# A change to a kernel

A Trainium2 kernel in raw Bass. Each change is traced through the code before it is run; then its result is given, and at the end why.

## The inputs

From the reference program:

~~~python
D_MODEL = 1024
BATCH = 1
SEQ = 1024
DEPTH = 2
DEC_BATCH = 8
DEC_SEQ = 8
PAST_LEN = 8192
PAGE_SIZE = 128
N_MIXERS = 2
N_POOL_LAYERS = (DEPTH + 1) // 2
N_GLA_LAYERS = DEPTH // 2
EXPAND = 2
D_INNER = EXPAND * D_MODEL
POOL_WINDOWS = (2, 4, 8, 16)
N_POOL_GROUPS = len(POOL_WINDOWS)
POOL_GROUP = D_INNER // N_POOL_GROUPS
POOL_BUF = max(POOL_WINDOWS) - 1
GLA_HEADS = 4
GLA_DK = D_MODEL // 2
GLA_DV = D_INNER
GLA_HK = GLA_DK // GLA_HEADS
GLA_HV = GLA_DV // GLA_HEADS
GLA_RANK = 16
GLA_GATE_NORM = 16.0
GLA_CHUNK = 32
GLA_IN = 2 * GLA_DK + 2 * GLA_DV + GLA_RANK
EPS = 1e-6
F32 = jnp.float32
kernel_name = 'hybrid_pool_gla_adaln_step'
_drawn_inputs = setup_inputs
def setup_inputs(seed: int = 0) -> dict:
    key = jax.random.key(seed)
    ks = jax.random.split(key, 20)
    nrm = lambda k, s, sc: jax.random.normal(k, s, F32) * sc
    return {
        'x_prompt': nrm(ks[0], (BATCH, SEQ, D_MODEL), 1.0),
        'x_sample': nrm(ks[1], (DEC_BATCH, DEC_SEQ, D_MODEL), 1.0),
        'c_prompt': nrm(ks[2], (BATCH, D_MODEL), 1.0),
        'c_sample': nrm(ks[3], (DEC_BATCH, D_MODEL), 1.0),
        'state_pool': nrm(ks[4], (N_POOL_LAYERS, DEC_BATCH, POOL_BUF, D_INNER), 1.0),
        'state_gla': nrm(ks[5], (N_GLA_LAYERS, DEC_BATCH, GLA_HEADS, GLA_HK, GLA_HV), 1.0),
        'ada_w': nrm(ks[6], (DEPTH, D_MODEL, 3 * D_MODEL), 0.5 * D_MODEL ** -0.5),
        'ada_b': nrm(ks[7], (DEPTH, 3 * D_MODEL), 0.02),
        'norm_g': 1.0 + nrm(ks[8], (DEPTH, D_MODEL), 0.02),
        'pool_w_in': nrm(ks[9], (N_POOL_LAYERS, D_MODEL, 2 * D_INNER), D_MODEL ** -0.5),
        'pool_w_grp': nrm(ks[10], (N_POOL_LAYERS, N_POOL_GROUPS, POOL_GROUP, POOL_GROUP), POOL_GROUP ** -0.5),
        'pool_scale': 1.0 + nrm(ks[11], (N_POOL_LAYERS, D_INNER), 0.02),
        'pool_w_out': nrm(ks[12], (N_POOL_LAYERS, D_INNER, D_MODEL), D_INNER ** -0.5),
        'gla_w_in': nrm(ks[13], (N_GLA_LAYERS, D_MODEL, GLA_IN), D_MODEL ** -0.5),
        'gla_w_gate_up': nrm(ks[14], (N_GLA_LAYERS, GLA_RANK, GLA_DK), GLA_RANK ** -0.5),
        'gla_b_gate': nrm(ks[15], (N_GLA_LAYERS, GLA_DK), 0.1),
        'gla_norm_g': 1.0 + nrm(ks[16], (N_GLA_LAYERS, GLA_DV), 0.02),
        'gla_w_out': nrm(ks[17], (N_GLA_LAYERS, GLA_DV, D_MODEL), GLA_DV ** -0.5),
        'final_g': 1.0 + nrm(ks[18], (D_MODEL,), 0.02),
    }
def setup_inputs(seed=0):
    import zlib
    import numpy as np
    out = dict(_drawn_inputs(seed))
    spreads = {}
    factors = {'pool_scale': 8.0, 'gla_norm_g': 8.0, 'final_g': 2.896}
    for name, (base, spread) in spreads.items():
        noise = np.random.default_rng([zlib.crc32(name.encode()), seed]).standard_normal(out[name].shape)
        drawn = base * np.exp(spread * noise) if base else spread * noise
        out[name] = __import__('jax').numpy.asarray(drawn.astype(out[name].dtype))
    for name, factor in factors.items():
        out[name] = (out[name] * factor).astype(out[name].dtype)
    return out
~~~

## The kernel

This version passes the check below. Parts that the changes do not touch are left out, as marked.

~~~python
import concourse.bass as bass
from concourse import mybir
from contextlib import ExitStack
P = 128
D = 1024
DI = 2048
KD = D // P
NG = 4
GW = DI // NG
KG = GW // P
TP = 1024
NB = 8
TS = 8
NS = NB * TS
T = TP + NS
# ... lines 16 to 22 left out
NSUP = TP // SUP
EPS = 1e-6
NC_ = 1 + NB
NT = [(0, 364), (364, 362), (726, 362)]
N2P = TP - NT[2][0]
# ... lines 28 to 40 left out
        self.unit, self.slot, self.names, self.after = {}, {}, [], []
        self.set, self.place, self.in_set = [], [], [0, 0]
# ... lines 43 to 53 left out
def trunk(nc, x_prompt, x_sample, c_prompt, c_sample, state_pool, state_gla, ada_w, ada_b, norm_g,
# ... lines 55 to 57 left out
    f32, f32r, i8 = mybir.dt.float32, mybir.dt.float32r, mybir.dt.int8
    ACT, ALU = mybir.ActivationFunctionType, mybir.AluOpType
    ds = bass.ds
    PP, GP = Plan(POOL_PLAN), Plan(GLA_PLAN)
    ctx = ExitStack()
    with ctx:
        def sb(name, shape, dt=f32, stack=ctx):
            return stack.enter_context(nc.sbuf_tensor(name, shape, dt))
# ... lines 66 to 78 stand in the diff
        xT = sb("xT", [P, KD, T])
        oT = sb("oT", [P, KG, T])
        stage = sb("stage", [P, 2, 1024])
# ... lines 82 to 88 stand in the diff
        hist = sb("hist", [NB * BUF, 2, P], stack=early)
# ... lines 90 to 95 stand in the diff
        w_gl_hi = sb("w_gl_hi", [P, KD, RANK], f32r, stack=low_rank)
        w_gl_lo = sb("w_gl_lo", [P, KD, RANK], f32r, stack=low_rank)
        low_rank.close()
        S = sb("S", [P, GW])
        qd = sb("qd", [P, SUP])
        qs = sb("qs", [P, SUP])
# ... lines 102 to 109 stand in the diff
        start = ExitStack()
        ada0_parts = sb("ada0", [P, 4, KG * T], stack=start)
        ada0 = [ada0_parts[:, i, 0:KD * 512].rearrange("p (k n) -> p k n", k=KD) for i in (0, 2, 1, 3)]
        start.close()
        end = ExitStack()
        y_rows = sb("y_rows", [P, NSUP + 1, D], stack=end)
        g_rows = sb("g_rows", [P, D], stack=end)
        squares = sb("squares", [P, D], stack=end)
        y_sum = sb("y_sum", [P, NSUP + 1], stack=end)
        y_rms = sb("y_rms", [P, NSUP + 1], stack=end)
        end.close()
        h_hi = sb("h_hi", [P, KD, T], f32r)
        h_lo = sb("h_lo", [P, KD, T], f32r)
        heads = ExitStack()
        qT = sb("qT", [P, T], stack=heads)
        kT = sb("kT", [P, T], stack=heads)
        L = sb("L", [P, T], stack=heads)
        Kp = sb("Kp", [P, 4, SUP], stack=heads)
# ... lines 128 to 135 stand in the diff
        start.close()
        between = ExitStack()
        sq_all = sb("sq_all", [P, KD, T], stack=between)
        between.close()
        a_hi = sb("a_hi", [P, KG, T], f32r)
# ... lines 141 to 147 stand in the diff
        rms_diag = G[:, 0:T]
        rms_row = G[:, 0:T]
        sqx = [PQ[:, i * 364:(i + 1) * 364] for i in range(4)]
        ht = [PQ[:, (4 + i) * 364:(5 + i) * 364] for i in range(2)]
        hto = [PQ[:, 6 * 364:7 * 364], G[:, KD * NS:KD * NS + 364]]
        hs = G[:, 0:KD * NS].rearrange("p (k t) -> p k t", k=KD)
        xrow = [G[:, 0:D], PQ[:, 0:D], PQ[:, 1300:1300 + D], SZ[:, 0:D], stage[:, 0, :]] + \
               [oT[:, i, 0:D] for i in range(KG)]
        rstd = SZ
# ... lines 157 to 163 stand in the diff
        psX = ctx.enter_context(nc.psum_tensor("psX", [P, 2, 512], f32))
        X = [psX[:, i, :] for i in range(2)]
        ps_y = [psA[:, 0:2, :], psB[:, 0:2, :], psX[:, :, :]]
        def sem(name):
            return ctx.enter_context(nc.semaphore(name))
# ... lines 169 to 182 left out
        chain_v, chain_a, chain_p = sem("chain_v"), sem("chain_a"), sem("chain_p")
# ... lines 184 to 208 left out
        smp_att, smp_attr, smp_kT, ksm_ready = sem("smp_att"), sem("smp_attr"), sem("smp_kT"), sem("ksm_ready")
        s0_loaded = [sem(f"s0_loaded{i}") for i in range(4)]
        s0_stored = [sem(f"s0_stored{i}") for i in range(4)]
        s0_ready, smp_upd = sem("s0_ready"), sem("smp_upd")
        S_stored = sem("S_stored")
        smp_o_done, smp_o_evac, smp_ksT = sem("smp_o_done"), sem("smp_o_evac"), sem("smp_ksT")
# ... lines 215 to 227 left out
        def split_slot(lay, plan, eng, g, j):
# ... lines 229 to 231 left out
            nc.scalar.activation(w_hi[:, j % 2, :], stage[:, j % 2, :], ACT.Copy).then_inc(lay.hi_done, 1)
        def lo_slots(lay, plan, eng, g, j):
            eng.wait_ge(lay.hi_done, g * plan.slots + j + 1)
            nc.gpsimd.tensor_tensor(w_lo[:, j % 2, :], stage[:, j % 2, :], w_hi[:, j % 2, :].bitcast(f32),
                                    ALU.subtract).then_inc(lay.lo_done, 1)
# ... lines 237 to 279 left out
        def h_vector(dve, r, mod, before):
            def low(i):
# ... lines 282 to 284 left out
                nc.vector.scalar_tensor_tensor(
                    out=h_lo[:, k, n0:n0 + w], in0=ht[(i // 2) % 2][:, 0:w], scalar=mod[:, k, 0:1],
                    in1=h_hi[:, k, n0:n0 + w].bitcast(f32), op0=ALU.add, op1=ALU.subtract).then_inc(h_ready, 1)
            def scaled_x(i):
# ... lines 289 to 292 left out
                nc.vector.scalar_tensor_tensor(
                    out=(hto if k % 2 else ht)[(i // 2) % 2][:, 0:w], in0=xT[:, k, n0:n0 + w],
                    scalar=mod[:, 8 + k, 0:1], in1=rstd[:, n0:n0 + w], op0=ALU.mult, op1=ALU.mult).then_inc(ht_ready, 1)
            for i in range(0, 24, 2):
                if i in before:
                    before[i]()
                if i == 16:
# ... lines 300 to 304 left out
                    nc.vector.tensor_tensor(h4, x_s, r_s, ALU.mult).then_inc(hs_ready, 1)
                    dve.wait_ge(hs_ready, 3 * r + 1)
                    nc.vector.tensor_tensor(h4, h4, a_s, ALU.mult).then_inc(hs_ready, 1)
                    dve.wait_ge(hs_ready, 3 * r + 2)
                    nc.vector.tensor_tensor(h4, h4, sh_s, ALU.add).then_inc(hs_ready, 1)
# ... lines 310 to 315 left out
            nc.vector.tensor_tensor(h_lo[:, :, TP:T], hs, h_hi[:, :, TP:T].bitcast(f32),
                                    ALU.subtract).then_inc(h_ready, 1)
        def h_pool(pool, r):
            for i in range(1, 24, 2):
# ... lines 320 to 322 left out
                nc.gpsimd.tensor_tensor(h_lo[:, k, n0:n0 + w], hto[(i // 2) % 2][:, 0:w],
                                        h_hi[:, k, n0:n0 + w].bitcast(f32), ALU.subtract).then_inc(h_odd_ready, 1)
        def h_scalar(act, r, mod, before):
# ... lines 326 to 337 left out
            nc.scalar.activation(h_hi[:, :, TP:T], hs, ACT.Copy).then_inc(hshi_ready, 1)
        def mod_finish(dve, r, mod, k0, k1):
            g_b = vecT[:, V_NG + 8 * r + k0:V_NG + 8 * r + k1].unsqueeze(2).broadcast_to([P, k1 - k0, NC_])
            nc.vector.scalar_tensor_tensor(out=mod[:, 8 + k0:8 + k1, :], in0=mod[:, 8 + k0:8 + k1, :], scalar=1.0,
                                           in1=g_b, op0=ALU.add, op1=ALU.mult).then_inc(mod_ready, 1)
# ... lines 343 to 378 left out
        def add_branch(dve, lay, plan, g, name, mod, chain):
            for half in range(2):
# ... lines 381 to 384 left out
                nc.vector.tensor_tensor(gs_tmp[:].rearrange("p (b t) -> p b t", b=NB),
                                        src[:, 2, N2P:N2P + NS].rearrange("p (b t) -> p b t", b=NB),
                                        mod[:, 16 + m, 1:NC_].unsqueeze(2).broadcast_to([P, NB, TS]),
                                        ALU.mult).then_inc(chain_v, 1)
# ... lines 389 to 395 left out
                nc.vector.tensor_tensor(xT[:, m, TP:T], xT[:, m, TP:T], gs_tmp[:], ALU.add).then_inc(chain_v, 1)
                chain[0] += 1
                dve.wait_ge(chain_v, chain[0])
        def gate_tile(dve, lay, plan, g, i, chain):
            u = plan.unit[f"Z{i}"]
            dve.wait_ge(lay.evac[plan.set[u]], evacs(plan, g, u))
            nc.vector.tensor_tensor(oT[:, i, :], oT[:, i, :], SZ[:], ALU.mult).then_inc(chain_v, 1)
# ... lines 403 to 407 left out
            nc.vector.tensor_tensor(a_lo[:, i, :], oT[:, i, :], a_hi[:, i, :].bitcast(f32),
                                    ALU.subtract).then_inc(lay.act_ready, 1)
            dve.wait_ge(lay.act_ready, g * KG + i + 1)
        def add_head(dve, g, name, chain):
            for half in range(2):
# ... lines 413 to 416 left out
                nc.vector.tensor_tensor(row[:, TP:T].rearrange("p (b t) -> p b t", b=NB),
                                        src[:, 2, N2P:N2P + NS].rearrange("p (b t) -> p b t", b=NB),
                                        mods[1][:, 16 + m, 1:NC_].unsqueeze(2).broadcast_to([P, NB, TS]),
                                        ALU.mult).then_inc(chain_v, 1)
# ... lines 421 to 426 left out
                nc.vector.tensor_tensor(row[:, TP:T], row[:, TP:T], rms_row[:, TP:T], ALU.mult).then_inc(chain_v, 1)
                chain[0] += 1
                dve.wait_ge(chain_v, chain[0])
                nc.vector.tensor_tensor(xT[:, m, :], xT[:, m, :], row, ALU.add).then_inc(L1.evac[GP.set[u]], 1)
# ... lines 431 to 448 left out
        def _(sp):
            sp.dma_start(c_rows[0:1, :], c_prompt).then_inc(c_loaded, 16)
            sp.dma_start(c_rows[1:NC_, :], c_sample).then_inc(c_loaded, 16)
# ... lines 452 to 462 left out
            for i, q in enumerate((0, 2, 1, 3, 4, 5)):
                dst = ada0[i] if i < 4 else ada0_gate[:, i - 4, :, :]
                sp.dma_start(dst, ada_v[0][:, :, q * 512:(q + 1) * 512]).then_inc(ada0_loaded[i], 16)
            sp.dma_start(new_pool_sample[0, :, 0:BUF - TS, :], state_pool[0, :, TS:BUF, :]).then_inc(copied, 16)
            with sp.Fori(0, NG) as g:
                def load(j):
# ... lines 469 to 471 left out
                    dst = stage[:, j % 2, :]
                    if name[0] in "UZ":
                        src = w_in0[:, :, ds(g * GW + (DI if name[0] == "Z" else 0) + i * P, P)]
                        dst = dst.rearrange("p (k n) -> p k n", k=KD)
                    else:
                        src = (w_grp if name[0] == "G" else w_out0)[:, ds(g * KG, KG), i * P:(i + 2) * P]
                        dst = dst.rearrange("p (k n) -> p k n", k=KG)
                    sp.dma_start(dst, src).then_inc(L0.w_loaded[j % 2], 16)
# ... lines 480 to 482 left out
                def load_hist(i):
                    wait_apart(sp, hist_T, g * KG + i + 1)
                    sp.dma_start(hist[:, i % 2, :], hist_v[:, ds(g * GW + i * P, P)]).then_inc(hist_loaded[i % 2], 16)
# ... lines 486 to 501 left out
            with sp.Fori(0, NG) as g:
# ... lines 503 to 515 left out
                def load(j):
                    slot_free(L1, GP, g, j, sp)
                    name = GP.names[j]
                    dst = stage[:, j % 2, :]
                    if name[0] == "O":
                        i = int(name[1])
                        src = w_out1[:, ds(g * KG, KG), i * P:(i + 2) * P]
                        dst = dst.rearrange("p (k n) -> p k n", k=KG)
                    else:
# ... lines 525 to 528 left out
                        dst = dst.rearrange("p (k n) -> p k n", k=KD)
                    sp.dma_start(dst, src).then_inc(L1.w_loaded[j % 2], 16)
# ... lines 531 to 547 left out
            sp.wait_ge(L1.act_ready, KG * NG)
            sp.dma_start(g_rows[:], final_g.unsqueeze(0).broadcast_to([P, D])).then_inc(g_rows_loaded, 16)
            for i in range(4):
                sp.wait_ge(s0_stored[i], 16 * (1 + 2 * NG))
            sp.wait_ge(S_stored, 16 * (1 + NG))
            for s in range(NSUP + 1):
                n = P if s < NSUP else NS
                sp.wait_ge(y_evac, s + 1)
                dst = y_prompt[0, s * P:(s + 1) * P, :] if s < NSUP else y_sample.rearrange("b t n -> (b t) n")
                sp.dma_start(dst, y_rows[0:n, s, :]).then_inc(y_stored, 16)
# ... lines 558 to 560 left out
        def _(pool):
            n = 0
            def link(ins):
                nonlocal n
                n += 1
                ins.then_inc(chain_p, 1)
                pool.wait_ge(chain_p, n)
            link(pool.memset(ident[:], 0.0))
            link(pool.affine_select(out=ident[:], in_=ident[:], compare_op=ALU.not_equal, fill=1.0, base=0,
                                    pattern=[[-1, P]], channel_multiplier=1))
            link(pool.memset(ones[:], 1.0))
# ... lines 572 to 588 stand in the diff
            for g in range(NG):
                w = 2 << g
                link(pool.memset(win_inv[:, g:g + 1], 1.0 / w))
                link(pool.memset(cnt_inv[:, g, :], 1.0 / w))
                for t in range(w - 1):
                    link(pool.memset(cnt_inv[:, g, t:t + 1], 1.0 / (t + 1)))
            link(pool.memset(eps[:], EPS))
# ... lines 596 to 599 left out
            with pool.Fori(0, NG) as g:
                for j in range(PP.slots):
                    lo_slots(L0, PP, pool, g, j)
            n0, w = NT[2]
            pool.wait_ge(x_final, 1)
            for k in range(KD):
                pool.tensor_tensor(sq_all[:, k, n0:n0 + w], xT[:, k, n0:n0 + w], xT[:, k, n0:n0 + w],
                                   ALU.mult).then_inc(sq_last_ready, 1)
            pool.wait_ge(wgl_hi, 1)
            pool.tensor_tensor(w_gl_lo[:], w_gl[:], w_gl_hi[:].bitcast(f32), ALU.subtract).then_inc(wgl_lo, 1)
# ... lines 610 to 612 left out
            with pool.Fori(0, NG) as g:
# ... lines 614 to 623 left out
                def square_sum(s):
# ... lines 625 to 627 left out
                    pool.tensor_tensor(q[:, 0:2 * n], q[:, 0:2 * n], q[:, 2 * n:4 * n], ALU.add).then_inc(chain_p, 1)
                    pool.wait_ge(chain_p, s + 1)
                    pool.tensor_tensor(q[:, 0:n], q[:, 0:n], q[:, n:2 * n], ALU.add).then_inc(osum_ready, 1)
# ... lines 631 to 646 left out
        def _(act):
            act.wait_ge(cT_done, 1)
            nc.scalar.activation(csT[:].rearrange("p k c -> p (k c)"), X[0][:, 0:KD * NC_], ACT.Silu).then_inc(cs_ready, 1)
            act.wait_ge(vT_done, 1)
            nc.scalar.activation(vecT[:], X[1][:, 0:NVEC], ACT.Copy).then_inc(vec_ready, 1)
            for s in range(NSUP + 1):
                n = P if s < NSUP else NS
                act.wait_ge(xT_done, s + 1)
                nc.scalar.activation(xT[:, :, s * P:s * P + n],
                                     ps[s % 2][:, 0:2, :].rearrange("p a (k t) -> p (a k) t", k=4)[:, :, 0:n],
                                     ACT.Copy).then_inc(xT_ready, 1)
# ... lines 658 to 675 left out
            with act.Fori(0, NG) as g:
                def u_out(i):
# ... lines 678 to 682 left out
                    nc.scalar.activation(seg[:, :, 0:BUF], X[0][:, 0:NB * BUF].rearrange("p (b r) -> p b r", b=NB),
                                         ACT.Copy).then_inc(hist_evac, 1)
# ... lines 685 to 692 left out
                def ada_row(a, mini):
# ... lines 694 to 696 left out
                    nc.scalar.activation(mod_row[:], X[1][0:NC_, P:2 * P], ACT.Copy).then_inc(mini_free, 1)
# ... lines 698 to 701 left out
                def tail_store(i):
# ... lines 703 to 706 left out
                    nc.scalar.activation(tail_out[:, i % 2, :], X[1][0:NS + BUF, 0:P], ACT.Copy).then_inc(mini_free, 1)
# ... lines 708 to 730 left out
            for i in range(2):
                act.wait_ge(tail_stored[i], 32 + 64 * NG)
# ... lines 733 to 735 left out
            nc.scalar.activation(w_gl_hi[:], w_gl[:], ACT.Copy).then_inc(wgl_hi, 1)
            act.wait_ge(mod_ready, 3)
            h_scalar(act, 1, mods[1], {2: lambda: root(act, 1, 1), 10: lambda: root(act, 1, 2)})
            with act.Fori(0, NG) as g:
                def copy_out(name, dst, scale=1.0, wait=None):
                    u = GP.unit[name]
                    act.wait_ge(L1.unit_done, units(GP, g, u + 1))
                    if wait:
# ... lines 744 to 749 stand in the diff
                copy_out("Q", qT[:], scale=float(P) ** -0.5)
                split_slot(L1, GP, act, g, 2)
                copy_out("K", kT[:])
                split_slot(L1, GP, act, g, 3)
                u = GP.unit["LG"]
                act.wait_ge(L1.unit_done, units(GP, g, u + 1))
                for t, (n0, w) in enumerate(NT):
                    last = nc.scalar.activation(L[:, n0:n0 + w], ps[GP.set[u]][:, t, 0:w], ACT.Identity,
# ... lines 758 to 765 left out
                copy_out("V0", vT[0])
                split_slot(L1, GP, act, g, 4)
                copy_out("V1", vT[1])
# ... lines 769 to 775 left out
                nc.scalar.activation(dec[:, NSUP:NSUP + NB], L[:, TP + TS - 1:T:TS], ACT.Exp).then_inc(dec_ready, 1)
# ... lines 777 to 779 left out
                nc.scalar.activation(ks_s[:], ks_s[:], ACT.Exp).then_inc(smp_exp, 1)
# ... lines 781 to 800 left out
                def ksT_out(s):
# ... lines 802 to 804 left out
                    nc.scalar.activation(ksT[:, s % 2, :], ps[1][:, 1, 0:P], ACT.Copy).then_inc(ksT_ready, 1)
                def o_out(s):
                    if s < NSUP:
                        act.wait_ge(o_done, g * NSUP + s + 1)
                        src, c = ps[1][:, 0, :], slice(s * SUP, (s + 1) * SUP)
                    else:
                        act.wait_ge(smp_o_done, g + 1)
                        src, c = X[1][:, 256:512], slice(TP, T)
                    if s >= 2:
                        act.wait_ge(oms_done, g * (NSUP + 1) + s - 1)
                    nc.scalar.activation(sqo[s % 2][:, 0:src.shape[1]], src, ACT.Square).then_inc(osq_ready, 1)
                    nc.scalar.activation(oT[:, :, c], src.rearrange("p (e t) -> p e t", e=KG), ACT.Copy)\
                        .then_inc(o_evac if s < NSUP else smp_o_evac, 1)
                def gate_in(i):
# ... lines 819 to 822 left out
                    for t, (n0, w) in enumerate(NT):
                        last = nc.scalar.activation(szT[i][:, n0:n0 + w], ps[GP.set[u]][:, t, 0:w], ACT.Silu)
                    last.then_inc(L1.evac[GP.set[u]], 1)
                def high(i):
                    act.wait_ge(gated, g * KG + i + 1)
                    nc.scalar.activation(a_hi[:, i, :], oT[:, i, :], ACT.Copy).then_inc(gated_hi, 1)
# ... lines 829 to 835 stand in the diff
                    if s in (0, 4):
                        gate_in(s // 4)
                    if s + 1 < NSUP:
                        ksT_out(s + 1)
# ... lines 840 to 850 left out
                nc.scalar.activation(rms_cols[:, 0:NSUP], X[1][:, 0:NSUP], ACT.Sqrt, bias=eps[:, 0:1],
                                     scale=1.0 / GW)
                nc.scalar.activation(rms_cols[0:NS, NSUP:NSUP + 1], X[1][0:NS, NSUP:NSUP + 1], ACT.Sqrt,
                                     bias=eps[0:NS, 0:1], scale=1.0 / GW).then_inc(orms_ready, 1)
# ... lines 855 to 879 left out
        def _(dve):
            chain = [0]
            def link(ins):
                chain[0] += 1
                ins.then_inc(chain_v, 1)
                dve.wait_ge(chain_v, chain[0])
# ... lines 886 to 897 left out
            def shift_scale(part):
                dve.wait_ge(mod_done, part + 1)
# ... lines 900 to 902 left out
                dve.wait_ge(mod_ready, part + 1)
# ... lines 904 to 914 left out
            with dve.Fori(0, NG) as g:
                chain[0] = 0
                def pool_tile(i):
# ... lines 918 to 920 left out
                    src, dst, have = s1, s2, 1
                    for k in range(3):
# ... lines 923 to 928 left out
                        src, dst, have = dst, src, lo
# ... lines 930 to 939 left out
                    nc.vector.tensor_tensor(diff[:, 0:16], diff[:, 0:16], G[:, BUF:BUF + 16],
                                            ALU.subtract).then_inc(pooled, 1)
                    dve.wait_ge(pooled, g * KG + i + 2)
                    link(nc.vector.tensor_copy(a_hi[:, i, :], diff))
                    nc.vector.tensor_tensor(a_lo[:, i, :], diff, a_hi[:, i, :].bitcast(f32),
                                            ALU.subtract).then_inc(diff_ready, 1)
# ... lines 946 to 962 left out
            dve.wait_ge(mini_free, 1 + MINIS * NG)
# ... lines 964 to 973 left out
            link(nc.vector.memset(G[NS:P, TP:T], 0.0))
            link(nc.vector.memset(att_s[:], 0.0))
            link(nc.vector.memset(att[:], 0.0))
            chain_restart()
            with dve.Fori(0, NG) as g:
                chain[0] = 0
                dve.wait_ge(sp_ready, g + 1)
                link(nc.vector.scalar_tensor_tensor(out=L[:], in0=L[:], scalar=0.0, in1=SZ[:], op0=ALU.min,
                                                    op1=ALU.subtract))
                link(nc.vector.tensor_scalar(L[:], L[:], 1.0 / 16.0, None, ALU.mult))
                for s in range(NSUP):
                    c = slice(s * SUP, (s + 1) * SUP)
                    nc.vector.tensor_tensor_scan(L[:, c], ones[:, 0:SUP], L[:, c], 0.0, ALU.mult, ALU.add)
                for b in range(NB):
                    c = slice(TP + b * TS, TP + (b + 1) * TS)
                    last = nc.vector.tensor_tensor_scan(L[:, c], ones[:, 0:TS], L[:, c], 0.0, ALU.mult, ALU.add)
                last.then_inc(lg_ready, 1)
                def v_rows(i):
                    u = GP.unit[f"VT{i}"]
                    dve.wait_ge(L1.unit_done, units(GP, g, u + 1))
# ... lines 994 to 1000 stand in the diff
                    if s >= 1:
                        dve.wait_ge(att_done, g * NSUP + s)
                    nc.vector.tensor_copy(qd[:, 0:CH], L[:, c0:c0 + CH])
                    nc.vector.tensor_tensor(qd[:, CH:SUP].rearrange("p (b t) -> p b t", b=3),
                                            L[:, c0 + CH:c0 + SUP].rearrange("p (b t) -> p b t", b=3),
                                            L[:, c0 + CH - 1:c0 + SUP - 1:CH].unsqueeze(2).broadcast_to([P, 3, CH]),
                                            ALU.subtract).then_inc(qd_arg, 1)
                def scale_qk(s):
                    c = slice(s * SUP, (s + 1) * SUP)
                    dve.wait_ge(qd_exp, g * NSUP + s + 1)
                    nc.vector.tensor_tensor(qd[:], qd[:], qT[:, c], ALU.mult).then_inc(qd_ready, 1)
                    dve.wait_ge(ks_exp, g * NSUP + s + 1)
                    nc.vector.tensor_tensor(ks[:], ks[:], kT[:, c], ALU.mult).then_inc(ks_ready, 1)
                def scale_qs(s):
                    dve.wait_ge(qs_exp, g * NSUP + s + 1)
                    nc.vector.tensor_tensor(qs[:], qs[:], qT[:, s * SUP:(s + 1) * SUP], ALU.mult).then_inc(qs_ready, 1)
                def att_out(s):
# ... lines 1018 to 1020 left out
                    nc.vector.copy_predicated(att[:, s % 2, :], causal[:], X[0][:, 0:P])\
                        .then_inc(att_ready, 1)
                def state(s):
                    if s == 0:
                        dve.wait_ge(S_stored, g * 16 + 16)
                        dve.wait_ge(upd_done, g * NSUP + s + 1)
                        nc.vector.tensor_copy(S[:], ps[1][:, 2, :]).then_inc(S_ready, 1)
                    else:
                        dve.wait_ge(upd_done, g * NSUP + s + 1)
                        dve.wait_ge(S_ready, g * NSUP + s)
# ... lines 1031 to 1040 stand in the diff
                        out=v[:, b, :], in0=v[:, b, :], scalar=dec[:, NSUP + b:NSUP + b + 1], in1=ps[1][:, 2, :],
                        op0=ALU.mult, op1=ALU.add).then_inc(s0_ready, 1)
                def gate_product(i):
                    u = GP.unit[f"Z{i}"]
                    dve.wait_ge(L1.evac[0], evacs(GP, g, u))
                    nc.vector.scalar_tensor_tensor(out=oT[:, i, :], in0=oT[:, i, :],
                                                   scalar=vecT[:, ds(g * KG + (V_GN + i), 1)], in1=szT[i],
                                                   op0=ALU.mult, op1=ALU.mult).then_inc(gated, 1)
                def low(i):
# ... lines 1050 to 1056 left out
                    nc.vector.tensor_tensor(a_lo[:, i, :], oT[:, i, :], a_hi[:, i, :].bitcast(f32),
                                            ALU.subtract).then_inc(L1.act_ready, 1)
# ... lines 1059 to 1061 left out
                l_end = L[:, TP + TS - 1:T:TS].unsqueeze(2).broadcast_to([P, NB, TS])
                nc.vector.tensor_tensor(ks_s[:].rearrange("p (b t) -> p b t", b=NB), l_end,
                                        L[:, TP:T].rearrange("p (b t) -> p b t", b=NB), ALU.subtract).then_inc(smp_arg, 1)
# ... lines 1065 to 1067 left out
                nc.vector.tensor_tensor(qd_s[:], qd_s[:], qT[:, TP:T], ALU.mult)
                nc.vector.tensor_tensor(ki_s[:], ki_s[:], kT[:, TP:T], ALU.mult)
                nc.vector.tensor_tensor(ks_s[:], ks_s[:], kT[:, TP:T], ALU.mult).then_inc(smp_ready, 1)
                dve.wait_ge(dec_ready, g + 1)
# ... lines 1072 to 1078 stand in the diff
                scale_qk(1)
                for s in range(NSUP + 2):
                    if s >= 2:
                        ks_rows(s - 2)
# ... lines 1083 to 1105 left out
                nc.vector.tensor_scalar(rms_diag[0:NS, TP:T], ident[0:NS, 0:NS], rms_cols[0:NS, NSUP:NSUP + 1], None,
                                        ALU.mult).then_inc(odiag_ready, 1)
# ... lines 1108 to 1121 left out
            for s in range(NSUP + 1):
# ... lines 1123 to 1126 left out
                nc.vector.scalar_tensor_tensor(out=y_rows[0:n, s, :], in0=ps_y[s % 3][0:n].rearrange("p a n -> p (a n)"),
                                               scalar=y_rms[0:n, s:s + 1], in1=g_rows[0:n, :], op0=ALU.mult,
                                               op1=ALU.mult).then_inc(y_evac, 1)
        @block.tensor
        def _(pe):
# ... lines 1132 to 1138 left out
            nc.tensor.transpose(X[1][:, 0:NVEC], vec_rows, ident[0:NVEC, 0:NVEC]).then_inc(vT_done, 1)
# ... lines 1140 to 1182 left out
            with pe.Fori(0, NG) as g:
# ... lines 1184 to 1199 left out
                def tail_mini(i):
# ... lines 1201 to 1205 left out
                    nc.tensor.transpose(X[1][0:NS + BUF, 0:P], tail[:], ident[:]).then_inc(mini_done, 1)
# ... lines 1207 to 1228 left out
            for t, (n0, width) in enumerate(NT):
                pe.wait_ge(h_ready, 13 + (13 if t == 2 else 4 * (t + 1)))
                pe.wait_ge(h_odd_ready, 12 + 4 * (t + 1))
                for k in range(KD):
                    for pas, (w, a) in enumerate(((w_gl_hi, h_hi), (w_gl_hi, h_lo), (w_gl_lo, h_hi))):
                        last = nc.tensor.matmul(ps[0][0:RANK, t, 0:width], w[:, k, :], a[:, k, n0:n0 + width],
# ... lines 1235 to 1238 left out
            with pe.Fori(0, NG) as g:
                def v_transpose(i):
                    u = GP.unit[f"VT{i}"]
                    src = GP.unit[f"V{i}"]
# ... lines 1243 to 1251 stand in the diff
                    set_ready(pe, L1, GP, g, u)
                    pe.wait_ge(wup_loaded, g * 48 + 48)
                    for t, (n0, width) in enumerate(NT):
                        last = nc.tensor.matmul(ps[GP.set[u]][:, t, 0:width], w_up[32 * t:32 * t + RANK, :],
                                                glT[32 * t:32 * t + RANK, 0:width],
# ... lines 1257 to 1259 left out
                def fill(n):
# ... lines 1261 to 1270 left out
                def scores(s):
# ... lines 1272 to 1275 left out
                    else:
                        pe.wait_ge(smp_attr, g + 1)
# ... lines 1278 to 1281 left out
                def key_rows(s):
# ... lines 1283 to 1285 left out
                    else:
                        pe.wait_ge(smp_ksT, g + 1)
                    nc.tensor.transpose(ps[1][:, 1, 0:P], ks[:], ident[:]).then_inc(kT_done, 1)
                def output(s):
# ... lines 1290 to 1292 left out
                    for e in range(KG):
                        last = nc.tensor.matmul(ps[1][:, 0, e * P:(e + 1) * P], v[:, s, e * P:(e + 1) * P],
                                                att[:, s % 2, :], start=(e == 0), stop=(s == 0 and e == KG - 1),
                                                skip_group_check=True)
# ... lines 1297 to 1299 left out
                    if s:
                        for e in range(KG):
                            last = nc.tensor.matmul(ps[1][:, 0, e * P:(e + 1) * P], S[:, e * P:(e + 1) * P],
                                                    qs[:], start=False, stop=(e == KG - 1), skip_group_check=True)
                    last.then_inc(o_done, 1)
                def update(s):
                    pe.wait_ge(ksT_ready, g * NSUP + s + 1)
                    if s >= 3:
                        pe.wait_ge(s0_ready, g * NB + s - 2)
                    nc.tensor.matmul(ps[1][:, 2, :], ksT[:, s % 2, :], v[:, s, :], start=True,
                                     stop=True).then_inc(upd_done, 1)
# ... lines 1311 to 1323 stand in the diff
                        c = 256 + e * NS + b * TS
                        last = nc.tensor.matmul(X[1][:, c:c + TS], v[:, b, e * P:(e + 1) * P],
                                                qd_s[:, b * TS:(b + 1) * TS], start=False,
                                                stop=(b == NB - 1 and e == KG - 1), skip_group_check=True)
                    if b == NB - 1:
                        last.then_inc(smp_o_done, 1)
                    pe.wait_ge(ksm_ready, g * NB + b + 1)
                    if b + 2 < NSUP:
# ... lines 1332 to 1343 stand in the diff
                log_decay()
                project(pe, L1, GP, g, "V0")
                project(pe, L1, GP, g, "V1")
                v_transpose(0)
# ... lines 1348 to 1351 left out
                fill(3)
                v_transpose(3)
                fill(1)
                sample_scores()
                fill(1)
# ... lines 1357 to 1359 left out
                fill(FILL_START - 5)
                for s in range(NSUP + 2):
                    if s <= NSUP:
                        fill(1)
# ... lines 1364 to 1424 left out
~~~

## The check

Each version is built for the chip and then run in the instruction-level simulator with its race detector on. The run must end, and the outputs must be finite and agree with the reference within bounds. A version can fail by a data race, a semaphore race, a deadlock, NaN or inf, wrong values, a read of memory that it has not written, or a refusal by the build. The simulator fills memory that was never written with NaN and refuses most reads of bytes that still belong to an earlier tile.

## Change 1, to the kernel above

~~~diff
--- before.py
+++ after.py
@@ -66,13 +66,12 @@
         ident = sb("ident", [P, P])
         ones = sb("ones", [P, P])
         causal = sb("causal", [P, P], i8)
-        causal_s = sb("causal_s", [NS, NS], i8)
-        seq_rows = sb("seq_rows", [NS, NB])
+        causal_s = sb("causal_s", [P, NS], i8)
+        seq_two = sb("seq_two", [P, 2, NB])
+        seq_rows = sb("seq_rows", [P, NB])
         vecT = sb("vecT", [P, NVEC])
         csT = sb("csT", [P, KD, NC_])
-        mods = [sb("mod0", [P, 24, NC_]), sb("mod1", [P, 24, NC_])]
-        win_on = sb("win_on", [P, NG, 3])
-        win_inv = sb("win_inv", [P, NG])
+        mod1 = sb("mod1", [P, 24, NC_])
         cnt_inv = sb("cnt_inv", [P, NG, 16])
         eps = sb("eps", [P, 1])
         gs_tmp = sb("gs_tmp", [P, NS])
@@ -82,7 +81,7 @@
         w_hi = sb("w_hi", [P, 2, 1024], f32r)
         w_lo = sb("w_lo", [P, 2, 1024], f32r)
         G = sb("G", [P, WE + 1])
-        PQ = sb("PQ", [P, 2568])
+        PQ = sb("PQ", [P, 2 * (T + NS) + 364])
         SZ = sb("SZ", [P, T])
         early = ExitStack()
         ada_stage = sb("ada_stage", [P, KD, P], stack=early)
@@ -90,6 +89,9 @@
         tail_out = sb("tail_out", [NS + BUF, 2, P], stack=early)
         tail = sb("tail", [P, NS + BUF], stack=early)
         mod_row = sb("mod_row", [NC_, P], stack=early)
+        mods = [sb("mod0", [P, 24, NC_], stack=early), mod1]
+        win_on = sb("win_on", [P, NG, 3], stack=early)
+        win_inv = sb("win_inv", [P, NG], stack=early)
         early.close()
         low_rank = ExitStack()
         w_gl = sb("w_gl", [P, KD, RANK], stack=low_rank)
@@ -102,8 +104,9 @@
         ks = sb("ks", [P, SUP])
         ksT = sb("ksT", [P, 2, P])
         att = sb("att", [P, 2, SUP])
-        att_s = sb("att_s", [NS, NS])
-        ksm = sb("ksm", [NS, 2, P])
+        att_s = sb("att_s", [P, NS])
+        att_hl = sb("att_hl", [P, 2, NS], f32r)
+        ksm = sb("ksm", [P, 2, P], f32r)
         dec = sb("dec", [P, NSUP + NB])
         rms_cols = sb("rms_cols", [P, NSUP + 1])
         w_up = sb("w_up", [P, P])
@@ -128,8 +131,9 @@
         qd_s = sb("qd_s", [P, NS], stack=heads)
         ki_s = sb("ki_s", [P, NS], stack=heads)
         ks_s = sb("ks_s", [P, NS], stack=heads)
-        ksT_s = sb("ksT_s", [NS, P], stack=heads)
-        v = sb("v", [P, NSUP + 1, GW], stack=heads)
+        ksT_s = sb("ksT_s", [P, P], stack=heads)
+        v = sb("v", [P, NSUP, GW], stack=heads)
+        v_s = sb("v_s", [P, GW], f32r, stack=heads)
         heads.close()
         start = ExitStack()
         ada0_gate = sb("ada0_gate", [P, 2, KD, 512], stack=start)
@@ -141,7 +145,7 @@
         a_lo = sb("a_lo", [P, KG, T], f32r)
         s1 = PQ[:, 0:WE]
         s2 = PQ[:, 1300:1300 + WE]
-        vT = [PQ[:, 0:T], PQ[:, T:2 * T]]
+        vT = [PQ[:, 0:T + NS], PQ[:, T + NS:2 * (T + NS)]]
         szT = [PQ[:, 0:T], PQ[:, T:2 * T], SZ[:], PQ[:, 0:T]]
         scaled = [SZ[:], PQ[:, T:2 * T]]
         sqo = [G[:, i * GW:(i + 1) * GW] for i in range(2)]
@@ -157,7 +161,7 @@
         vec_rows = ada_stage[0:NVEC, 0, :]
         c_rows = stage[0:NC_, 1, :]
         mod_rows = oT[0:NC_].rearrange("p k t -> p (k t)")[:, 0:3 * D]
-        glT = PQ[:, 2 * T:2 * T + NT[0][1]]
+        glT = PQ[:, 2 * (T + NS):2 * (T + NS) + NT[0][1]]
         psA = ctx.enter_context(nc.psum_tensor("psA", [P, 3, 512], f32))
         psB = ctx.enter_context(nc.psum_tensor("psB", [P, 3, 512], f32))
         ps = [psA, psB]
@@ -572,17 +576,22 @@
             link(pool.memset(causal[:], 1))
             link(pool.affine_select(out=causal[:], in_=causal[:], compare_op=ALU.is_ge, fill=0, base=0,
                                     pattern=[[1, P]], channel_multiplier=-1))
-            link(pool.memset(seq_rows[:], 1.0))
-            link(pool.affine_select(out=seq_rows[:], in_=seq_rows[:], compare_op=ALU.is_ge, fill=0.0, base=0,
-                                    pattern=[[-TS, NB]], channel_multiplier=1))
-            link(pool.affine_select(out=seq_rows[:], in_=seq_rows[:], compare_op=ALU.is_ge, fill=0.0, base=TS - 1,
-                                    pattern=[[TS, NB]], channel_multiplier=-1))
-            cs3 = causal_s[:].rearrange("p (b t) -> p b t", b=NB)
-            link(pool.memset(causal_s[:], 1))
-            link(pool.affine_select(out=cs3, in_=cs3, compare_op=ALU.is_ge, fill=0, base=0,
-                                    pattern=[[-TS, NB], [0, TS]], channel_multiplier=1))
-            link(pool.affine_select(out=cs3, in_=cs3, compare_op=ALU.is_ge, fill=0, base=0,
-                                    pattern=[[TS, NB], [1, TS]], channel_multiplier=-1))
+            link(pool.memset(seq_two[:], 1.0))
+            link(pool.affine_select(out=seq_two[:], in_=seq_two[:], compare_op=ALU.is_ge, fill=0.0, base=0,
+                                    pattern=[[-NS, 2], [-TS, NB]], channel_multiplier=1))
+            link(pool.affine_select(out=seq_two[:], in_=seq_two[:], compare_op=ALU.is_ge, fill=0.0, base=TS - 1,
+                                    pattern=[[NS, 2], [TS, NB]], channel_multiplier=-1))
+            link(pool.tensor_tensor(seq_rows[:], seq_two[:, 0, :], seq_two[:, 1, :], ALU.add))
+            causal_two = mod1[:].rearrange("p m c -> p (m c)")[:, 0:2 * NS].rearrange("p (h c) -> p h c", h=2)
+            for h in range(2):
+                cs3 = causal_two[:, h, :].rearrange("p (b t) -> p b t", b=NB)
+                link(pool.memset(cs3, 1.0))
+                link(pool.affine_select(out=cs3, in_=cs3, compare_op=ALU.is_ge, fill=0.0, base=-NS * h,
+                                        pattern=[[-TS, NB], [0, TS]], channel_multiplier=1))
+                link(pool.affine_select(out=cs3, in_=cs3, compare_op=ALU.is_ge, fill=0.0, base=NS * h,
+                                        pattern=[[TS, NB], [1, TS]], channel_multiplier=-1))
+            link(pool.tensor_tensor(causal_two[:, 0, :], causal_two[:, 0, :], causal_two[:, 1, :], ALU.add))
+            link(pool.tensor_copy(causal_s[:], causal_two[:, 0, :]))
             link(pool.memset(win_on[:], 0.0))
             for k in range(3):
                 link(pool.memset(win_on[:, k + 1:NG, k:k + 1], 1.0))
@@ -744,6 +753,8 @@
                         wait()
                     for t, (n0, w) in enumerate(NT):
                         last = nc.scalar.activation(dst[:, n0:n0 + w], ps[GP.set[u]][:, t, 0:w], ACT.Copy, scale=scale)
+                    if name[0] == "V":
+                        last = nc.scalar.activation(dst[:, T:T + NS], ps[GP.set[u]][:, 2, N2P:N2P + NS], ACT.Copy)
                     last.then_inc(L1.evac[GP.set[u]], 1)
                 split_slot(L1, GP, act, g, 0)
                 split_slot(L1, GP, act, g, 1)
@@ -829,7 +840,7 @@
                 exps(0)
                 exp_qs(0)
                 act.wait_ge(smp_kT, g + 1)
-                nc.scalar.activation(ksT_s[:], ps[1][0:NS, 1, 0:P], ACT.Copy).then_inc(smp_ksT, 1)
+                nc.scalar.activation(ksT_s[:], ps[1][:, 1, 0:P], ACT.Copy).then_inc(smp_ksT, 1)
                 ksT_out(0)
                 exps(1)
                 for s in range(NSUP):
@@ -994,7 +1005,9 @@
                     for half in range(2):
                         nc.vector.tensor_copy(v[:, 4 * half:4 * half + 4, i * P:(i + 1) * P],
                                               ps[1][:, half, :].rearrange("p (s n) -> p s n", s=4))
-                    nc.vector.tensor_copy(v[0:NS, NSUP, i * P:(i + 1) * P], ps[1][0:NS, 2, 0:P])\
+                    link(nc.vector.tensor_copy(v_s[:, i * P:(i + 1) * P], ps[1][:, 2, 0:P]))
+                    nc.vector.tensor_tensor(v_s[NS:P, i * P:(i + 1) * P], ps[1][NS:P, 2, 0:P],
+                                            v_s[NS:P, i * P:(i + 1) * P].bitcast(f32), ALU.subtract)\
                         .then_inc(L1.evac[1], 1)
                 def qd_args(s):
                     c0 = s * SUP
@@ -1031,10 +1044,12 @@
                         nc.vector.scalar_tensor_tensor(out=S[:], in0=S[:], scalar=dec[:, s:s + 1], in1=ps[1][:, 2, :],
                                                        op0=ALU.mult, op1=ALU.add).then_inc(S_ready, 1)
                 def ks_rows(b):
-                    if b >= 2:
-                        dve.wait_ge(smp_upd, g * NB + b - 1)
-                    nc.vector.tensor_scalar(ksm[:, b % 2, :], ksT_s[:], seq_rows[:, b:b + 1], None,
-                                            ALU.mult).then_inc(ksm_ready, 1)
+                    if b >= 1:
+                        dve.wait_ge(smp_upd, g * NB + b)
+                    link(nc.vector.tensor_scalar(ksm[:, 0, :], ksT_s[:], seq_rows[:, b:b + 1], None, ALU.mult))
+                    nc.vector.scalar_tensor_tensor(out=ksm[:, 1, :], in0=ksT_s[:], scalar=seq_rows[:, b:b + 1],
+                                                   in1=ksm[:, 0, :].bitcast(f32), op0=ALU.mult,
+                                                   op1=ALU.subtract).then_inc(ksm_ready, 1)
                 def sample_state(b):
                     dve.wait_ge(smp_upd, g * NB + b + 1)
                     nc.vector.scalar_tensor_tensor(
@@ -1072,7 +1087,10 @@
                 scale_qk(0)
                 scale_qs(0)
                 wait_apart(dve, smp_att, g + 1)
-                nc.vector.copy_predicated(att_s[:], causal_s[:], X[0][0:NS, 0:NS]).then_inc(smp_attr, 1)
+                link(nc.vector.copy_predicated(att_s[:], causal_s[:], X[0][:, 0:NS]))
+                link(nc.vector.tensor_copy(att_hl[:, 0, :], att_s[:]))
+                nc.vector.tensor_tensor(att_hl[:, 1, :], att_s[:], att_hl[:, 0, :].bitcast(f32),
+                                        ALU.subtract).then_inc(smp_attr, 1)
                 att_out(0)
                 dve.wait_ge(smp_ksT, g + 1)
                 qd_args(1)
@@ -1243,9 +1261,8 @@
                     set_ready(pe, L1, GP, g, u)
                     pe.wait_ge(L1.evac[GP.set[src]], evacs(GP, g, src))
                     for s in range(NSUP + 1):
-                        n = P if s < NSUP else NS
-                        last = nc.tensor.transpose(ps[GP.set[u]][0:n, s // 4, (s % 4) * P:(s % 4 + 1) * P],
-                                                   vT[i % 2][:, s * P:s * P + n], ident[:])
+                        last = nc.tensor.transpose(ps[GP.set[u]][:, s // 4, (s % 4) * P:(s % 4 + 1) * P],
+                                                   vT[i % 2][:, s * P:(s + 1) * P], ident[:])
                     last.then_inc(L1.unit_done, 1)
                 def log_decay():
                     u = GP.unit["LG"]
@@ -1311,13 +1328,19 @@
                 def sample_scores():
                     set_ready(pe, L1, GP, g, GP.unit["ATT"])
                     pe.wait_ge(smp_ready, g + 1)
-                    nc.tensor.matmul(X[0][0:NS, 0:NS], ki_s[:], qd_s[:], start=True, stop=True).then_inc(smp_att, 1)
-                    nc.tensor.transpose(ps[1][0:NS, 1, 0:P], ks_s[:], ident[:]).then_inc(smp_kT, 1)
+                    for half in (slice(0, NS), slice(NS, P)):
+                        last = nc.tensor.matmul(X[0][half, 0:NS], ki_s[:], qd_s[:], start=True, stop=True)
+                    last.then_inc(smp_att, 1)
+                    for half in (slice(0, NS), slice(NS, P)):
+                        last = nc.tensor.matmul(ps[1][half, 1, 0:P], ks_s[:], ident[:], start=True, stop=True)
+                    last.then_inc(smp_kT, 1)
                 def sample_intra():
                     pe.wait_ge(smp_attr, g + 1)
                     for e in range(KG):
-                        nc.tensor.matmul(X[1][:, 256 + e * NS:256 + (e + 1) * NS], v[0:NS, NSUP, e * P:(e + 1) * P],
-                                         att_s[:], start=(e == 0), stop=False, skip_group_check=True)
+                        for part in range(2):
+                            nc.tensor.matmul(X[1][:, 256 + e * NS:256 + (e + 1) * NS], v_s[:, e * P:(e + 1) * P],
+                                             att_hl[:, part, :], start=(e == 0 and part == 0), stop=False,
+                                             skip_group_check=True)
                 def sample(b):
                     pe.wait_ge(s0_loaded[b % 4], g * 32 + (b // 4) * 16 + 16)
                     for e in range(KG):
@@ -1332,12 +1355,12 @@
                         pe.wait_ge(S_ready, g * NSUP + b + 3)
                     else:
                         pe.wait_ge(s0_ready, g * NB + b)
-                    nc.tensor.matmul(ps[1][:, 2, :], ksm[:, b % 2, :], v[0:NS, NSUP, :], start=True,
+                    nc.tensor.matmul(ps[1][:, 2, :], ksm[:, 0, :], v_s[:], start=True, stop=False)
+                    nc.tensor.matmul(ps[1][:, 2, :], ksm[:, 1, :], v_s[:], start=False,
                                      stop=True).then_inc(smp_upd, 1)
                 def mean_square(s):
-                    n = P if s < NSUP else NS
                     pe.wait_ge(osum_ready, g * (NSUP + 1) + s + 1)
-                    nc.tensor.matmul(X[1][0:n, s:s + 1], sqo[s % 2][:, 0:n], ones[:, 0:1], start=False,
+                    nc.tensor.matmul(X[1][:, s:s + 1], sqo[s % 2][:, 0:P], ones[:, 0:1], start=False,
                                      stop=True, skip_group_check=True).then_inc(oms_done, 1)
                 for name in ("Q", "K"):
                     project(pe, L1, GP, g, name)
~~~

### Trace

1. Hunks in order.
- Constants: `causal_s`, `seq_rows` go to 128 partitions; `seq_two` is new; `mod0`, `win_on`, `win_inv` leave the permanent area; `mod1` stays.
- `PQ` grows from 2568 to 2·1152+364 = 2668 columns.
- `early` gains `mod0`, `win_on`, `win_inv`.
- `att_s` goes to 128 rows; `att_hl` is new; `ksm` becomes f32r.
- `ksT_s` goes to 128 rows; `v` loses slot 8; `v_s` f32r is new.
- `vT` halves are 1152 wide; `glT` moves to 2304:2668.
- Pool mask construction, using `mod1` as scratch.
- ACT: a second V copy and a full-height `ksT_s` copy.
- DVE: `v_rows`, `ks_rows`, `att_hl`.
- PE: full-height transposes, two half-height outputs in `sample_scores`, doubled matmuls in `sample_intra` and the update, full-height `mean_square`.

2. Space. Permanent growth is 64 (`seq_two`) + 400 (`PQ`) + 512 (`att_hl`) − 864 − 48 − 16 = +48 bytes. `v` and `v_s` together hold 16384+2048 bytes, the old 18432. Heads: 3·4352+2048+768+512+18432 = 34816, exactly `a_hi` plus `a_lo`. The remainder: xT 34816, oT 17408, stage 8192, w_hi/w_lo 16384, PQ 10672, SZ 4352, h_hi/h_lo 69632, a pair 34816, overlay tenants 8040, constants 2980 plus `vecT`. That is 207292 plus `vecT` and `G`, whose widths are on left-out lines. `s2` in the old PQ bounds WE by 1268, so G takes at most 5076; `vecT`, at most 128 rows transposed, takes at most 512. The bound is 212880, against about 208 KiB usable. Allocation padding is not included, so this is close.

3. Masks. Is `seq_rows` right in both halves? For h, p − 64h − 8b ≥ 0 and 7 − p + 64h + 8b ≥ 0: p=0..7 for b=0,h=0; p=64..71 for b=0,h=1; p=120..127 for b=7,h=1. The two are disjoint, so the sum is 0 or 1. For `causal_two`, key p' = p−64h must be between 8b and 8b+t, the required causal block. Scratch is 128 of `mod1`'s 216 columns, each step linked. `mod1` is filled later, during layer 0; DVE's pool tiles there need `cnt_inv`, which Pool writes after the masks. The start-up waits are left out.

4. V rows. ACT writes dst[0:1088], then dst[1088:1152] from bank 2 columns 298:362, the sample columns. PE transposes s=8 from 1024:1152: in range, rows 0..63 and 64..127 both carry the sample. DVE copies all 128 rows to `v_s`, waits by `link`, then rows 64..127 become PSUM − rounded value. Both inputs start at partition 64, with only one from PSUM. So `v_s` is hi over lo. The evac increment is on the last instruction.

5. PQ overlap. `vT[0]` now ends at 1152 and enters 1088:1152 of `szT[1]` and `scaled[1]`. Can V0 of g+1 overwrite a row still being added? Q, K and LG precede V0 and use the two PSUM sets; each set's reuse needs the preceding evac, and `add_head` increments evac on the xT addition that reads `row`. Those readers finish first. `gate_in` writes szT[1] at trip 4, after all V transposes. `glT` stays inside 2668 and outside both vT halves.

6. Sample scores. Two fp32 matmuls of M=64 write X[0] partitions 0:64 and 64:128. By the PSUM page of the Trainium skill, a starting matmul clears only the quadrants that it writes, so the second does not disturb the first. PE matmuls complete in order, so the increment on the second covers both. The identity matmul yields ksᵀ twice in bank 1; ACT reads all 128 rows after `smp_kT`. `copy_predicated` reads 128 written rows, and `att_s` is zeroed first. The links order the hi and lo parts.

7. Arithmetic. `sample_intra` sums (att_hi+att_lo)·(v_hi+v_lo) over the duplicated rows, which is the product once and not twice. Only e=0, part=0 starts; other columns have clear bits and overwrite, and part 1 then adds. The update similarly uses `ksm` 0 with start, then 1 without. All f32r operands are written under f32r tiles.

8. Single-buffered `ksm`. ks_rows(0) has no wait, but sample_state(7) of the previous group waited for all updates. ks_rows(1) waits for smp_upd 8g+1; ks_rows(7) waits for 8g+7. Can this hang? sample(b−1) needs ksm_ready 8g+b and, while b ≤ 6, S_ready 8g+b+2, i.e. state(b+1); for b = 7 it needs s0_ready 8g+6 instead. ks_rows(b) opens DVE trip b+2, so state(b+1) is past if state(s) sits in trip s. `update(b+2)` already needs s0_ready for b−1, which needs the same smp_upd value. That fits; the remaining loop order is left out.

9. `mean_square(8)` reads sqo[0][:, 0:128]. `o_out(8)` squares 256 columns, and the sums change 0:128 before `osum_ready`; all are finite and written. Rows 64..127 of column 8 are never used, since Sqrt takes `[0:NS]`. This closes.

10. The overlay. `early` runs ada_stage 0..4096, hist ..5120, tail_out ..6144, tail ..6460, mod_row ..6972, mod0 ..7836, win_on ..7884, win_inv ..7900. The later tenants put `att_hl` at 5888..6400, ksm ..7424, dec ..7492, rms_cols ..7528, w_up ..8040. Formerly `w_up` began at 7016, past the old end 6972. It now covers the end of `mod0`, whose gate rows 16..23 `add_branch` reads until layer 0 finishes. ksm, dec and rms_cols come after layer-1 projections, which need h from the final x. Does the first `w_up` DMA wait for those reads? Its issuing lines, and the SP waits before them, are left out. A race would follow if it is prefetched; no printed line shows that it is.

11. Weighing. Arithmetic, counts and operand placement close. The riskiest access is `w_up` over `mod0`, with the space margin next. Among printed accesses the riskiest is the single `ksm` pair, closed by `dve.wait_ge(smp_upd, g * NB + b)`. The forecast is a pass, with a race on the first `w_up` load as the main alternative.

Verdict before the run: it passes the check (chance of passing: 63 in 100).

### Result

The version passed the check. It also gave the right result on a Trainium2 chip.

## Why change 1 passed

A near version failed with a data race:

~~~text
RaceCondition: Single-core race (core 0)
WRITE(cnt_inv) without proper synchronization with prior op WRITE(ada0) that updates ada0_loaded0 to 16, but this WRITE only waited on ada0_loaded0 >= 0. The prior op is SDMA packets on HWDGE queue of SP (qSPDynamicHW) engines 0,1,2,3,4,5,6,7,8,9,10,11,12,13,14,15 (#17 on engine 0).
Prior Instruction I-69 :  SP DMACopy out=[dt.float32@ada0_set:[[17408, 128], [512, 8], [1, 512]]] in=[dt.float32@in_ada_w_set:[[3072, 128], [393216, 8], [1, 512]]] queue=qSPDynamicHW mode=Copy oob_is_err=True cce_op=AluOpType.bypass single_packet=False ant_dge_precooked=True  update:S[ada0_loaded0]+=16
[cut]
~~~

From that version to this one:

~~~diff
--- before.py
+++ after.py
@@ -73,4 +73,5 @@
         csT = sb("csT", [P, KD, NC_])
         mod1 = sb("mod1", [P, 24, NC_])
+        cnt_inv = sb("cnt_inv", [P, NG, 16])
         eps = sb("eps", [P, 1])
         gs_tmp = sb("gs_tmp", [P, NS])
@@ -92,5 +93,4 @@
         win_on = sb("win_on", [P, NG, 3], stack=early)
         win_inv = sb("win_inv", [P, NG], stack=early)
-        cnt_inv = sb("cnt_inv", [P, NG, 16], stack=early)
         early.close()
         low_rank = ExitStack()
~~~

The tightest place is the overlay: `early` is closed and its bytes reused by the later small buffers, behind which `ada0` starts. The first `ada0` load has no ordering with Pool's opening memsets. The rule comes from the code's allocations and the message: whatever Pool initialises there must end before `ada0`.

Without padding, `early` is 4096+1024+1024+316+512+864+48+16 = 7900 bytes. The tenants `S` through `w_up` are 2048+3·512+1024+1024+256+512+1024+64+36+512 = 8036. So `win_on` and `win_inv` end 136 bytes short of `ada0`.

The near version adds `cnt_inv = sb("cnt_inv", [P, NG, 16], stack=early)`, 256 bytes, at 7900 to 8156. Its last 120 bytes lie in `ada0[0]`. SP's load into it (I-69) raises `ada0_loaded0` to 16, and the message says the `cnt_inv` write "only waited on ada0_loaded0 >= 0". DMA and Pool could land in either order, spoiling either the counts or the weights. What this does on a chip was not run.

Here `cnt_inv = sb("cnt_inv", [P, NG, 16])` is permanent, as in the kernel before the change, so no later tile takes its bytes. The passing simulator run reports no race in the overlay, and the separate chip run gave the right result.

The trace in hindsight. The forecast was right, but step 10, which held the decisive sizes, compared the `early` tenants with the later tenants and never with the start of `ada0`, the boundary of the near version's race. Step 10, "dec ..7492": `dec` is 16 floats, 64 bytes, so it ends at 7488, `rms_cols` at 7524, `w_up` at 8036. "Formerly `w_up` began at 7016": 7012. Step 2's "overlay tenants 8040" is 8036, making its bound 212876. Steps 2, 3, 8 and 10 leaned on left-out lines: widths, start-up waits, loop order, the `w_up` load. The pass settles that the build finds space, that the single `ksm` pair does not hang, and that the simulator finds no race on `w_up` over `mod0`.

To carry over. When buffers move into an overlaid stack, add up both tenants in bytes; if the early one can outgrow the later one, check its last writes against DMAs into the buffer allocated next.
